# A change to a kernel

A Trainium2 kernel in Tile. Each change is traced through the code before it is run; then its result is given, and at the end why.

## The inputs

From the reference program:

~~~python
D_MODEL = 1024
BATCH = 1
SEQ = 1024
DEPTH = 1
MIX_WIDTH = D_MODEL
DIFF_WIDTH = MIX_WIDTH // 2
RET_WIDTH = MIX_WIDTH - DIFF_WIDTH
N_DIFF_HEADS = 4
DIFF_V_DIM = DIFF_WIDTH // N_DIFF_HEADS
DIFF_QK_DIM = DIFF_V_DIM // 2
N_RET_HEADS = 4
RET_V_DIM = RET_WIDTH // N_RET_HEADS
RET_QK_DIM = RET_V_DIM // 2
DIFF_QK_COLS = N_DIFF_HEADS * 2 * DIFF_QK_DIM
RET_QK_COLS = N_RET_HEADS * RET_QK_DIM
SPLIT_SIZES = (DIFF_QK_COLS, DIFF_QK_COLS, DIFF_WIDTH, RET_QK_COLS, RET_QK_COLS, RET_WIDTH, RET_WIDTH)
SPLIT_POINTS = (512, 1024, 1536, 1792, 2048, 2560)
IN_COLS = 3072
ROPE_THETA = 500000.0
ROPE_FRACTION = 4
RET_THETA = 10000.0
Q_BLOCK = 128
RET_CHUNK = 128
N_KEYS = 128
N_EXPERTS = N_KEYS * N_KEYS
PEER_HEADS = 8
PEER_TOPK = 16
PEER_KEY_DIM = 256
PEER_TOKEN_BLOCK = 128
EPS = 1e-6
kernel_name = 'hybrid_diffattn_retnet_peer_encoder'
_drawn_inputs = setup_inputs
def setup_inputs(seed: int = 0) -> dict:
    key = jax.random.key(seed)
    ks = jax.random.split(key, 16)
    f32 = jnp.float32
    nrm = jax.random.normal
    x = nrm(ks[0], (BATCH, SEQ, D_MODEL), f32)
    attn_norm_g = 1.0 + 0.02 * nrm(ks[1], (DEPTH, D_MODEL), f32)
    w_in = nrm(ks[2], (DEPTH, D_MODEL, IN_COLS), f32) * D_MODEL ** -0.5
    diff_lambda = 0.1 * nrm(ks[3], (DEPTH, 4, DIFF_QK_DIM), f32)
    diff_norm_g = 1.0 + 0.02 * nrm(ks[4], (DEPTH, DIFF_V_DIM), f32)
    gammas = 1.0 - jnp.exp2(-5.0 - jnp.arange(N_RET_HEADS, dtype=f32))
    base = jnp.log(-jnp.log(gammas))
    ret_log_decay = base[None, None, :] + 0.05 * nrm(ks[5], (DEPTH, 2, N_RET_HEADS), f32)
    ret_norm_g = 1.0 + 0.02 * nrm(ks[6], (DEPTH, N_RET_HEADS, RET_V_DIM), f32)
    w_out = nrm(ks[7], (DEPTH, MIX_WIDTH, D_MODEL), f32) * MIX_WIDTH ** -0.5
    ffn_norm_g = 1.0 + 0.02 * nrm(ks[8], (DEPTH, D_MODEL), f32)
    peer_w_query = nrm(ks[9], (DEPTH, D_MODEL, PEER_HEADS * PEER_KEY_DIM), f32) * D_MODEL ** -0.5
    peer_sub_keys = nrm(ks[10], (DEPTH, PEER_HEADS, 2, N_KEYS, PEER_KEY_DIM // 2), f32) * (PEER_KEY_DIM // 2) ** -0.5
    peer_u = nrm(ks[11], (DEPTH, N_EXPERTS, D_MODEL), f32) * D_MODEL ** -0.5
    peer_v = nrm(ks[12], (DEPTH, N_EXPERTS, D_MODEL), f32) * PEER_HEADS ** -0.5
    final_norm_g = 1.0 + 0.02 * nrm(ks[13], (D_MODEL,), f32)
    return {'x': x, 'attn_norm_g': attn_norm_g, 'w_in': w_in, 'diff_lambda': diff_lambda,
            'diff_norm_g': diff_norm_g, 'ret_log_decay': ret_log_decay, 'ret_norm_g': ret_norm_g,
            'w_out': w_out, 'ffn_norm_g': ffn_norm_g, 'peer_w_query': peer_w_query,
            'peer_sub_keys': peer_sub_keys, 'peer_u': peer_u, 'peer_v': peer_v,
            'final_norm_g': final_norm_g}
def setup_inputs(seed=0):
    import zlib
    import numpy as np
    out = dict(_drawn_inputs(seed))
    spreads = {}
    factors = {'diff_lambda': 5.582,
     'diff_norm_g': 10.19,
     'ret_norm_g': 11.058,
     'ffn_norm_g': 7.558,
     'final_norm_g': 20.765}
    for name, (base, spread) in spreads.items():
        noise = np.random.default_rng([zlib.crc32(name.encode()), seed]).standard_normal(out[name].shape)
        drawn = base * np.exp(spread * noise) if base else spread * noise
        out[name] = __import__('jax').numpy.asarray(drawn.astype(out[name].dtype))
    for name, factor in factors.items():
        out[name] = (out[name] * factor).astype(out[name].dtype)
    return out
~~~

## The kernel

This version passes the check below. Parts that the changes do not touch are left out, as marked.

~~~python
import math
from contextlib import ExitStack
import numpy as np
import concourse.bass as bass
import concourse.tile as tile
from concourse import mybir
from concourse.masks import make_identity
F32 = mybir.dt.float32
F32R = mybir.dt.float32r
I32 = mybir.dt.int32
BF16 = mybir.dt.bfloat16
U32 = mybir.dt.uint32
AF = mybir.ActivationFunctionType
ALU = mybir.AluOpType
AX = mybir.AxisListType
PSUM = bass.MemoryType.PSUM
DRAM = bass.MemoryType.DRAM
P = 128
D = 1024
T = 1024
NT = T // P
DC = D // P
EPS = 1e-6
LAMBDA_INIT = 0.8 - 0.6 * math.exp(-0.3 * 0)
HP = 16
TOPK = 16
NCAND = 80
NG = 3
SETS = {"A": list(range(NG)), "B": list(range(NG, NT))}
GB = 4
RATE = 2.0 * NG + 1
PO_BUFS = 2
GROUPS = (("rqk", 1536), ("rv", 2048), ("rg", 2560), ("dq", 0), ("dk", 512), ("dv", 1024))
def peer_layer(tc, ap, dbg=None):
    nc = tc.nc
    V, S, G, PE = nc.vector, nc.scalar, nc.gpsimd, nc.tensor
    dbg = dbg or {}
    def bc(a, shape):
        return a.to_broadcast(shape)
    def split(hi, lo, src, scale=None):
        if scale is None:
            S.activation(hi, src, AF.Copy)
            V.tensor_tensor(lo, src, hi.bitcast(F32), op=ALU.subtract)
        else:
            S.activation(hi, src, AF.Copy, scale=scale)
            V.scalar_tensor_tensor(lo, src, scale, hi.bitcast(F32), op0=ALU.mult, op1=ALU.subtract)
    def mm3(out, ah, al, bh, bl, first, last):
        PE.matmul(out, ah, bh, start=first, stop=False)
        PE.matmul(out, ah, bl, start=False, stop=False)
        PE.matmul(out, al, bh, start=False, stop=last)
    with ExitStack() as top:
        const = top.enter_context(tc.tile_pool(name="const", bufs=1))
        dram = top.enter_context(tc.tile_pool(name="dram", bufs=1, space=DRAM))
        ident = const.tile([P, P], F32, name="ident")
        make_identity(nc, ident)
        mhalf = const.tile([P, 8], F32, name="mhalf")
        V.memset(mhalf, -0.5)
        def rsqrt(out, ssq, n, tmp):
            V.tensor_scalar(tmp, ssq, 1.0 / n, EPS, op0=ALU.mult, op1=ALU.add)
            G.tensor_tensor(out, tmp, mhalf[:, : out.shape[1]], op=ALU.pow)
        qk_dr = {n_: dram.tile([4, 2, P, T], F32, name=n_ + "_dr") for n_ in ("dq", "dk")}
        v_dr = dram.tile([T, 2, 512], F32, name="v_dr")
        x1_dr = [dram.tile([P, D], F32, name=f"x1_dr{t}") for t in range(NT)]
        xn_dr = [dram.tile([P, D], F32, name=f"xn_dr{t}") for t in range(NT)]
        mixp = ExitStack()
        mx = mixp.enter_context(tc.tile_pool(name="mx", bufs=1))
        mixr = mx.tile([P, NT, 512], F32, name="mixr")
        with ExitStack() as es:
            rps = ExitStack()
            rp = rps.enter_context(tc.tile_pool(name="rp", bufs=1, side="right"))
            pa = es.enter_context(tc.tile_pool(name="pa", bufs=1))
            pw = es.enter_context(tc.tile_pool(name="pw", bufs=2))
            ps = es.enter_context(tc.tile_pool(name="pm", bufs=1, space=PSUM))
            attn_g = pa.tile([P, DC], F32, name="attn_g")
            S.dma_start(attn_g, ap["attn_g"])
            rqk = [rp.tile([P, 512], F32, name=f"rqk{t}") for t in range(NT)]
            rv = [rp.tile([P, 512], F32, name=f"rv{t}") for t in range(NT)]
            rsx = pa.tile([P, NT], F32, name="rsx")
            rsx8 = pa.tile([P, NT], F32, name="rsx8")
            tmx = pa.tile([P, NT], F32, name="tmx")
            tabs = {}
            def consts():
                for n_, w in (("cos_r", 64), ("sin_r", 64), ("cos_d", 16), ("sin_d", 16)):
                    tabs[n_] = pa.tile([P, NT, w], F32, name=n_)
                    S.dma_start(tabs[n_], ap[n_])
                lg = rp.tile([P, 8], F32, name="lg")
                S.dma_start(lg, bc(ap["ret_ld"], [P, 8]))
                dist = rp.tile([P, 2, P], F32, name="dist")
                S.dma_start(dist, ap["dist"])
                ramp = rp.tile([P, 4], F32, name="ramp")
                S.dma_start(ramp, ap["ramp"])
                ret_g = rp.tile([P, 512], F32, name="ret_g")
                S.dma_start(ret_g, bc(ap["ret_g"], [P, 512]))
                S.activation(lg, lg, AF.Exp)
                V.tensor_scalar_mul(lg, lg, -1.0)
                decT = rp.tile([P, 4, P], F32, name="decT")
                for h in range(4):
                    tb = pw.tile([P, P], F32, name="tb", bufs=1)
                    V.tensor_scalar(tb, dist[:, 1], lg[:, 4 + h:5 + h], None, op0=ALU.mult)
                    V.scalar_tensor_tensor(tb, dist[:, 0], lg[:, h:h + 1], tb, op0=ALU.mult, op1=ALU.add)
                    S.activation(decT[:, h], tb, AF.Exp)
                qkd = rp.tile([P, 4, 4], F32, name="qkd")
                for k in range(4):
                    o = 4 * (k % 2)
                    V.tensor_scalar(qkd[:, k], lg[:, o:o + 4], ramp[:, k:k + 1], None, op0=ALU.mult)
                S.activation(qkd, qkd, AF.Exp)
                cdec = rp.tile([P, 8], F32, name="cdec")
                S.activation(cdec, lg, AF.Exp, scale=float(P))
                tabs.update(ret_g=ret_g, decT=decT, qkd=qkd, cdec=cdec)
            ones = pa.tile([P, 1], F32, name="ones")
            V.memset(ones, 1.0)
            def stats(half, p):
                s = slice(4 * half, 4 * half + 4)
                V.tensor_scalar(tmx[:, s], p[:, 0, 0:4], 1.0 / D, EPS, op0=ALU.mult, op1=ALU.add)
                G.tensor_tensor(rsx[:, s], tmx[:, s], mhalf[:, 0:4], op=ALU.pow)
                V.tensor_scalar_mul(rsx8[:, s], rsx[:, s], 0.125)
            def rope(t, x, n, half, nm):
                cos, sin = tabs["cos_" + nm], tabs["sin_" + nm]
                g = x.rearrange("p (g d) -> p g d", d=64)
                w = 2 * half
                t1 = pw.tile([P, n, w], F32, name="t1" + nm)
                t2 = pw.tile([P, n, w], F32, name="t2" + nm)
                V.tensor_tensor(t1, g[:, :, 0:w], bc(cos[:, t, None, :], [P, n, w]), op=ALU.mult)
                G.tensor_tensor(t2[:, :, 0:half], g[:, :, half:w],
                                bc(sin[:, t, None, 0:half], [P, n, half]), op=ALU.mult)
                G.tensor_tensor(t2[:, :, half:w], g[:, :, 0:half],
                                bc(sin[:, t, None, half:w], [P, n, half]), op=ALU.mult)
                V.tensor_tensor(g[:, :, 0:w], t1, t2, op=ALU.add)
            def evac(nm, t, o):
                r = rsx[:, t:t + 1]
                if nm == "rqk":
                    S.activation(rqk[t][:, 0:256], o[:, 0:256], AF.Copy, scale=r)
                    S.activation(rqk[t][:, 256:512], o[:, 256:512], AF.Copy, scale=rsx8[:, t:t + 1])
                    rope(t, rqk[t], 8, 32, "r")
                elif nm == "rv":
                    S.activation(rv[t], o, AF.Copy, scale=r)
                elif nm == "rg":
                    S.activation(mixr[:, t], o, AF.Silu, scale=r)
                elif nm == "dv":
                    vs = pw.tile([P, 2, 512], F32R, name="vs")
                    split(vs[:, 0], vs[:, 1], o, r)
                    nc.sync.dma_start(v_dr[t * P:(t + 1) * P], vs.bitcast(F32))
                else:
                    qn = pw.tile([P, 512], F32, name="qn")
                    S.activation(qn, o, AF.Copy, scale=rsx8[:, t:t + 1] if nm == "dq" else r)
                    rope(t, qn, 8, 8, "d")
                    return qn
                return None
            def heads(nm, t, qn):
                p = ps.tile([P, 4, P], F32, name="tp")
                for h in range(4):
                    PE.transpose(p[:, h, :], qn[:, h * P:(h + 1) * P], ident)
                qs = pw.tile([P, 4, 2, P], F32R, name="qs")
                split(qs[:, :, 0], qs[:, :, 1], p)
                nc.sync.dma_start(qk_dr[nm].rearrange("h s p t -> p (h s) t")[:, :, t * P:(t + 1) * P],
                                  qs.rearrange("p h s t -> p (h s) t").bitcast(F32))
            st = [rp.tile([P, 4, P], F32, name=f"st{c}") for c in range(NT)]
            def retention():
                qkd, cdec, decT, ret_g = (tabs[n_] for n_ in ("qkd", "cdec", "decT", "ret_g"))
                V.memset(st[0][0:64], 0.0)
                V.memset(st[NT - 1][64:128], 0.0)
                for c in range(NT):
                    kd = pw.tile([P, 4, 2, 64], F32, name="kd")
                    k4 = rqk[c][:, 256:512].rearrange("p (h d) -> p h d", d=64)
                    for k in range(2):
                        G.tensor_tensor(kd[:, :, k, :], k4, bc(qkd[:, 2 + k, :, None], [P, 4, 64]), op=ALU.mult)
                    yield
                    u = ps.tile([P, 4, P], F32, name="ro")
                    for h in range(4):
                        PE.matmul(u[:, h, :], kd[:, h].rearrange("p s d -> p (s d)"),
                                  rv[c][:, h * P:(h + 1) * P], start=True, stop=True)
                    if c + 1 < NT:
                        S.activation(st[c + 1][0:64], u[0:64], AF.Copy)
                    if c:
                        S.activation(st[c - 1][64:128], u[64:128], AF.Copy)
                for i in range(1, NT - 1):
                    for lo, a, b, o in ((0, i, i + 1, 0), (64, NT - 1 - i, NT - 2 - i, 4)):
                        s = slice(lo, lo + 64)
                        for h in range(4):
                            V.scalar_tensor_tensor(st[b][s, h], st[a][s, h], cdec[s, o + h:o + h + 1], st[b][s, h],
# ... lines 181 to 183 left out
                for c in range(NT):
                    qd = pw.tile([P, 4, 2, 64], F32, name="qd", bufs=1)
                    q4 = rqk[c][:, 0:256].rearrange("p (h d) -> p h d", d=64)
                    for k in range(2):
                        G.tensor_tensor(qd[:, :, k, :], q4, bc(qkd[:, k, :, None], [P, 4, 64]), op=ALU.mult)
                    p = ps.tile([P, 4, P], F32, name="tp")
                    for k in range(4):
                        PE.transpose(p[:, k, :], rqk[c][:, k * P:(k + 1) * P], ident)
                    qT = pw.tile([P, 2, 2, P], F32, name="rqT", bufs=1)
                    S.activation(qT.rearrange("p a b t -> p (a b) t"), p, AF.Copy)
                    yield
                    pi = ps.tile([P, 2, 4, P], F32, name="pin")
                    for h in range(4):
                        s = slice(64 * (h % 2), 64 * (h % 2) + 64)
                        PE.matmul(pi[:, h % 2, h // 2, :], qT[s, 1, h // 2, :], qT[s, 0, h // 2, :],
                                  start=True, stop=True)
                    it = pw.tile([P, 4, P], F32, name="it", bufs=1)
                    V.tensor_tensor(it.rearrange("p (a b) t -> p b a t", b=2), pi[:, :, 0:2, :],
                                    decT.rearrange("p (a b) t -> p b a t", b=2), op=ALU.mult)
                    p = ps.tile([P, 4, P], F32, name="tp")
                    for h in range(4):
                        PE.transpose(p[:, h, :], qd[:, h].rearrange("p s d -> p (s d)"), ident)
                    qdT = pw.tile([P, 4, P], F32, name="qdT", bufs=1)
                    S.activation(qdT, p, AF.Copy)
                    yield
                    po = ps.tile([P, 4, P], F32, name="ro")
                    for h in range(4):
                        PE.matmul(po[:, h, :], it[:, h], rv[c][:, h * P:(h + 1) * P], start=True, stop=False)
                        PE.matmul(po[:, h, :], qdT[:, h], st[c][:, h], start=False, stop=True)
                    mu = pw.tile([P, 4], F32, name="mu")
                    V.reduce_sum(mu, po, axis=AX.X)
                    V.tensor_scalar_mul(mu, mu, 1.0 / P)
                    ce = pw.tile([P, 4, P], F32, name="ce")
                    V.tensor_tensor(ce, po, bc(mu[:, :, None], [P, 4, P]), op=ALU.subtract)
                    sq = pw.tile([P, 4, P], F32, name="sq", bufs=1)
                    S.activation(sq, ce, AF.Square)
                    sv = pw.tile([P, 4], F32, name="sv")
                    V.reduce_sum(sv, sq, axis=AX.X)
                    rs = pw.tile([P, 4], F32, name="rs")
                    tm = pw.tile([P, 4], F32, name="tm")
# ... lines 224 to 230 left out
            def load_x(half, squares):
                xs["h"], xs["l"] = [], []
                for c in range(DC):
                    xr = pw.tile([P, 512], F32, name="xr")
                    nc.sync.dma_start(xr, ap["xT"][c * P:(c + 1) * P, half * 512:half * 512 + 512])
                    xh = pa.tile([P, 512], F32R, name=f"xh{c}", tag=f"xh{c}")
                    xl = pa.tile([P, 512], F32R, name=f"xl{c}", tag=f"xl{c}")
                    split(xh, xl, xr, attn_g[:, c:c + 1])
                    if squares is not None:
                        sq = pw.tile([P, 512], F32, name="xsq")
                        G.tensor_tensor(sq, xr, xr, op=ALU.mult)
                        for t in range(4):
                            PE.matmul(squares[:, 0, t:t + 1], sq[:, t * P:t * P + P], ones,
                                      start=c == 0 and t == 0, stop=c == DC - 1 and t == 3)
                    xs["h"].append(xh)
                    xs["l"].append(xl)
                    yield
            order = [(1, "rqk"), (1, "rv"), (0, "rqk"), (0, "rv"), (0, "rg"), (0, "dq"), (0, "dk"), (0, "dv"),
                     (1, "rg"), (1, "dq"), (1, "dk"), (1, "dv")]
            steps, limit = 0, 26
            gidx = {n_: i for i, (n_, _) in enumerate(GROUPS)}
            ret = retention()
            credit, at_half, late = 0.0, None, []
            for gi, (half, nm) in enumerate(order):
                squares = ps.tile([P, 4, P], F32, name="ro") if gi in (0, 2) else None
                xg = iter(()) if half == at_half else load_x(half, squares)
                at_half = half
                os = [ps.tile([P, 512], F32, name="om", bufs=4) for _ in range(4)]
                for c2 in range(DC // 2):
                    for _ in range(2):
                        next(xg, None)
                    wr = pw.tile([P, 2, 512], F32, name="wr")
                    nc.sync.dma_start(wr, ap["w_in"][gidx[nm], c2])
                    wh = pw.tile([P, 2, 512], F32R, name="wh", bufs=4)
                    wl = pw.tile([P, 2, 512], F32R, name="wl", bufs=4)
# ... lines 266 to 269 left out
                    for k, tt in ks:
                        c = 2 * c2 + k
                        ts_ = slice(tt * P, tt * P + P)
                        mm3(os[tt], xs["h"][c][:, ts_], xs["l"][c][:, ts_], wh[:, k], wl[:, k], c == 0, c == DC - 1)
                    if late:
                        heads(*late.pop(0))
                    if gi >= 4:
                        credit += 1.5
                        while credit >= 1 and (gi > 8 or steps < limit):
                            credit -= 1
                            steps += 1
                            next(ret, None)
                if gi == 0:
                    consts()
                if squares is not None:
                    stats(half, squares)
                if gi == 10:
                    for _ in ret:
                        pass
                    rps.close()
                for tt in range(4):
                    t = 4 * half + tt
                    qn = evac(nm, t, os[tt])
                    if qn is not None:
                        late.append((nm, t, qn))
        kqs = ExitStack()
        pk = kqs.enter_context(tc.tile_pool(name="kq", bufs=2, side="right"))
        mixa = mixp.enter_context(tc.tile_pool(name="mxa", bufs=1)).tile([P, NT, 512], F32, name="mixa")
        wop = ExitStack()
        wo0 = wop.enter_context(tc.tile_pool(name="wo0", bufs=1))
        woh, wol = {}, {}
        def load_wo(pool, c):
            wr = wo0.tile([P, D], F32, name="wor")
            nc.sync.dma_start(wr, ap["w_out"][c * P:(c + 1) * P, :])
            woh[c] = pool.tile([P, D], F32R, name=f"woh{c}")
            wol[c] = pool.tile([P, D], F32R, name=f"wol{c}")
            split(woh[c], wol[c], wr)
        with ExitStack() as es:
            pc = es.enter_context(tc.tile_pool(name="ac", bufs=1))
            pw = es.enter_context(tc.tile_pool(name="aw", bufs=2))
            ps = es.enter_context(tc.tile_pool(name="aps", bufs=2, space=PSUM))
            lamt = pc.tile([P, 4, 64], F32, name="lamt")
            S.dma_start(lamt, bc(ap["diff_lambda"], [P, 256]).rearrange("p (a d) -> p a d", d=64))
            lpr = pc.tile([P, 2, 64], F32, name="lpr")
            l4 = lamt.rearrange("p (a b) d -> p a b d", b=2)
            V.tensor_tensor(lpr, l4[:, :, 0, :], l4[:, :, 1, :], op=ALU.mult)
            le = pc.tile([P, 2], F32, name="le")
            V.reduce_sum(le, lpr, axis=AX.X)
            S.activation(le, le, AF.Exp)
            nlam = pc.tile([P, 1], F32, name="nlam")
            V.tensor_tensor(nlam, le[:, 1:2], le[:, 0:1], op=ALU.subtract)
            V.tensor_scalar_add(nlam, nlam, -LAMBDA_INIT)
            dg = pc.tile([P, P], F32, name="dg")
            S.dma_start(dg, bc(ap["diff_g"], [P, P]))
            V.tensor_scalar_mul(dg, dg, 1.0 - LAMBDA_INIT)
            ah = [pc.tile([P, 4, 512], F32R, name=f"ah{k}", tag=f"ah{k}") for k in range(2)]
            al = [pc.tile([P, 4, 512], F32R, name=f"al{k}", tag=f"al{k}") for k in range(2)]
            kq, rc = {}, {}
            def load_kq(h):
                kt = pk.tile([P, 2, 2, T], F32R, name="kt")
                vt = pw.tile([P, 2, NT, P], F32R, name="vt")
                qt = pk.tile([P, 2, T], F32R, name="qt")
                k_dr = qk_dr["dk"][h].rearrange("s (m d) t -> d m s t", m=2)
                q_dr = qk_dr["dq"][h].rearrange("s (m d) t -> s d m t", m=2)
                for u in range(2):
                    s = slice(64 * u, 64 * u + 64)
                    nc.sync.dma_start(qt[s].bitcast(F32), q_dr[u])
                    for m in range(2):
                        nc.sync.dma_start(kt[s, m].bitcast(F32), k_dr[:, m])
                for u in range(2):
                    nc.sync.dma_start(vt[:, u].bitcast(F32), v_dr.rearrange("(t p) s c -> p s t c", p=P)[:, u, :, h * P:(h + 1) * P])
                kq[h] = kt, qt, vt
            def scores(h, g, t):
                kt, qt, _ = kq[h]
                tk = slice(g * 512 + t * P, g * 512 + t * P + P)
                if t == 0:
                    rc[h, g] = pw.tile([P, 4], F32, name="rcs", bufs=3)
                e, sm = [], []
                for m in range(2):
                    pq = ps.tile([P, T], F32, name="scp")
                    for k in range(2):
                        ks = slice(512 * k, 512 * k + 512)
                        for r in range(2):
                            PE.matmul(pq[:, ks], qt[:, m, tk], kt[:, m, r, ks], start=r == 0, stop=r == 1)
                    mxv = pw.tile([P, 1], F32, name="mxv", bufs=6)
                    V.tensor_reduce(mxv, pq, AX.X, ALU.max, negate=True)
                    em = pw.tile([P, T], F32, name="em", bufs=6)
                    se = pw.tile([P, 1], F32, name="se", bufs=6)
                    S.activation(em, pq, AF.Exp, bias=mxv, accum_out=se)
                    e.append(em)
                    sm.append(se)
                return e, sm
            def combine(h, g, t, e, sm):
                cf = pw.tile([P, 1], F32, name="cf", bufs=4)
                V.reciprocal(rc[h, g][:, t:t + 1], sm[0])
                V.reciprocal(cf, sm[1])
                V.scalar_tensor_tensor(cf, cf, sm[0], nlam, op0=ALU.mult, op1=ALU.mult)
                if t % 2:
                    V.scalar_tensor_tensor(e[0], e[1], cf, e[0], op0=ALU.mult, op1=ALU.add)
                else:
                    S.activation(e[1], e[1], AF.Copy, scale=cf)
                    G.tensor_tensor(e[0], e[0], e[1], op=ALU.add)
                return e[0]
            def turn(t, aa):
                tk = slice(t * P, t * P + P)
                for k in range(2):
                    p = ps.tile([P, 4, P], F32, name="trp", bufs=3)
                    for j in range(4):
                        PE.transpose(p[:, j, :], aa[:, (4 * k + j) * P:(4 * k + j + 1) * P], ident)
                    split(ah[k][:, :, tk], al[k][:, :, tk], p)
            def values(h):
                vt = kq[h][2]
                po = ps.tile([P, 512], F32, name="avp", bufs=1)
                for j in range(NT):
                    mm3(po, vt[:, 0, j], vt[:, 1, j], ah[j // 4][:, j % 4], al[j // 4][:, j % 4],
                        j == 0, j == NT - 1)
                oT = pw.tile([P, 512], F32, name="oT")
                S.activation(oT, po, AF.Copy)
                return oT
            def norm(h, g, oT):
                p = ps.tile([P, 4, P], F32, name="avp", bufs=1)
                for t in range(4):
                    PE.transpose(p[:, t, :], oT[:, t * P:t * P + P], ident)
                at = pw.tile([P, 4, P], F32, name="at")
                V.tensor_tensor(at, p, bc(rc[h, g][:, :, None], [P, 4, P]), op=ALU.mult)
                sq = pw.tile([P, 4, P], F32, name="asq")
                S.activation(sq, at, AF.Square)
                sv = pw.tile([P, 4], F32, name="asv")
                V.reduce_sum(sv, sq, axis=AX.X)
                rs = pw.tile([P, 4], F32, name="ars")
                tm = pw.tile([P, 4], F32, name="atm")
                rsqrt(rs, sv, P, tm)
                G.tensor_tensor(at, at, bc(rs[:, :, None], [P, 4, P]), op=ALU.mult)
                G.tensor_tensor(mixa[:, 4 * g:4 * g + 4, h * P:(h + 1) * P], at,
                                bc(dg[:, None, :], [P, 4, P]), op=ALU.mult)
            units = [(h, g, t) for h in range(4) for g in range(2) for t in range(4)]
            load_kq(0)
            sc, aas = {}, {}
            done, oT = None, None
            for u in range(-2, len(units)):
                if u + 2 < len(units):
                    sc[u + 2] = scores(*units[u + 2])
                if u >= 0:
                    h, g, t = units[u]
                    if g == 0 and t == 1 and h < 3:
                        load_kq(h + 1)
                    if u >= 20 and u % 4 == 0:
                        load_wo(wo0, (u - 20) // 4)
                    if oT is not None:
                        norm(*done, oT)
                        oT = None
                    if t == 0 and u:
                        done = units[u - 1][:2]
                        oT = values(done[0])
# ... lines 424 to 426 left out
            norm(3, 1, values(3))
        kqs.close()
        if "mix" in dbg:
            for t in range(NT):
                nc.sync.dma_start(dbg["mix"][t * P:(t + 1) * P, 0:512], mixa[:, t])
                nc.sync.dma_start(dbg["mix"][t * P:(t + 1) * P, 512:1024], mixr[:, t])
        nB = len(SETS["B"])
        wB = nB * P
        px = top.enter_context(tc.tile_pool(name="px", bufs=1, side="right"))
        nT = {"B": [px.tile([P, DC, wB], F32R, name=n_) for n_ in ("nThB", "nTlB")]}
        def turned(ps, nm, i, xn, tag):
            hs = slice(i * P, i * P + P)
            for k in range(2):
                p = ps.tile([P, 4, P], F32, name=tag)
                for j in range(4):
                    PE.transpose(p[:, j, :], xn[:, (4 * k + j) * P:(4 * k + j + 1) * P], ident)
                split(nT[nm][0][:, 4 * k:4 * k + 4, hs], nT[nm][1][:, 4 * k:4 * k + 4, hs], p)
        with ExitStack() as es:
            pc = es.enter_context(tc.tile_pool(name="oc", bufs=1))
            pw = es.enter_context(tc.tile_pool(name="ow", bufs=2))
            ps = es.enter_context(tc.tile_pool(name="ops", bufs=2, space=PSUM))
            ffn_g = pc.tile([P, D], F32, name="ffn_g")
# ... lines 449 to 452 left out
            def mixed(t):
                mh = pw.tile([P, DC, P], F32R, name="mh")
                ml = pw.tile([P, DC, P], F32R, name="ml")
                for k, m in enumerate((mixa, mixr)):
                    p = ps.tile([P, 4, P], F32, name="otp")
                    for j in range(4):
                        PE.transpose(p[:, j, :], m[:, t, j * P:(j + 1) * P], ident)
                    split(mh[:, 4 * k:4 * k + 4], ml[:, 4 * k:4 * k + 4], p)
                return mh, ml
            def project(nm, t, mh, ml):
                xt = pw.tile([P, D], F32, name="xres")
                S.dma_start(xt, ap["x"][t * P:(t + 1) * P, :])
                for k in range(2):
                    ks = slice(512 * k, 512 * k + 512)
                    o = ps.tile([P, 512], F32, name="oop", bufs=4)
                    for c in range(DC):
                        mm3(o, mh[:, c], ml[:, c], woh[c][:, ks], wol[c][:, ks], c == 0, c == DC - 1)
                    V.tensor_tensor(xt[:, ks], o, xt[:, ks], op=ALU.add)
                nc.sync.dma_start(x1_dr[t], xt)
                sv = pw.tile([P, 1], F32, name="osv")
                xn = pw.tile([P, D], F32, name="xn")
                S.activation(xn, xt, AF.Square, accum_out=sv)
                rs = pw.tile([P, 1], F32, name="ors")
                tm = pw.tile([P, 1], F32, name="otm")
                rsqrt(rs, sv, D, tm)
                V.scalar_tensor_tensor(xn, xt, rs, ffn_g, op0=ALU.mult, op1=ALU.mult)
                if nm == "A":
                    nc.sync.dma_start(xn_dr[t], xn)
                if "x1" in dbg:
                    nc.sync.dma_start(dbg["x1"][t * P:(t + 1) * P, :], xt)
                    nc.sync.dma_start(dbg["xn"][t * P:(t + 1) * P, :], xn)
                return xn
            ms = mixed(todo[0][2])
            last = None
            for u, (nm, i, t) in enumerate(todo):
                nxt = mixed(todo[u + 1][2]) if u + 1 < len(todo) else None
                xn = project(nm, t, *ms)
                if last is not None and last[0] == "B":
                    turned(ps, *last, "otp")
                last = nm, i, xn
# ... lines 493 to 496 left out
        mixp.close()
        selp = {nm: ExitStack() for nm in ("A", "B")}
        sel = {}
        for nm in ("A", "B"):
            pool = selp[nm].enter_context(tc.tile_pool(name="sel" + nm, bufs=1))
            sel[nm] = [pool.tile([P, len(SETS[nm]), 8, TOPK], F32, name=f"sel{nm}{k}") for k in range(3)]
        def experts(nm, pw, ps, wb, pq_bufs, sc_bufs):
            n = len(SETS[nm])
            parts = 1 if n <= 4 else 2
            w = n * P // parts
            iot = pw.tile([P, TOPK, TOPK], BF16, name="iot", bufs=1)
            G.iota(iot, pattern=[[1, TOPK], [0, TOPK]], base=0, channel_multiplier=0,
                   allow_small_or_imprecise_dtypes=True)
            def top16(vals, idxs, s, n, nm):
                V.max(vals[:, 0:8], s)
                V.max_index(idxs[:, 0:8], vals[:, 0:8], s)
                s2 = pw.tile([P, n], F32, name="s2" + nm)
                V.match_replace(s2, vals[:, 0:8], s, -3.4e38)
                V.max(vals[:, 8:16], s2)
                V.max_index(idxs[:, 8:16], vals[:, 8:16], s2)
            def pairs(tv):
                cs = pw.tile([P, n, NCAND], F32, name="cs")
                V.tensor_tensor(cs[:, :, 0:16], bc(tv[:, :, 0, 0:1], [P, n, 16]), tv[:, :, 1, :], op=ALU.add)
                G.tensor_tensor(cs[:, :, 16:72].rearrange("p n (r w) -> p n r w", w=8),
                                bc(tv[:, :, 0, 1:8, None], [P, n, 7, 8]),
                                bc(tv[:, :, 1, None, 0:8], [P, n, 7, 8]), op=ALU.add)
                V.tensor_tensor(cs[:, :, 72:80], tv[:, :, 0, 8:16], bc(tv[:, :, 1, 0:1], [P, n, 8]), op=ALU.add)
                return cs
            def choose(h, cs, ti):
                tif = pw.tile([P, n, 2, TOPK], BF16, name="tif")
                V.tensor_copy(tif.rearrange("p n a k -> p (n a k)"), ti.rearrange("p n a k -> p (n a k)"))
                bv = pw.tile([P, n, TOPK], F32, name="bv")
                bp = pw.tile([P, n, TOPK], U32, name="bp")
# ... lines 530 to 532 left out
                r8 = pw.tile([P, n, TOPK], U32, name="r8")
                V.tensor_scalar(f(r8), f(bp), 3, None, op0=ALU.logical_shift_right)
                ex = pw.tile([P, n, TOPK], F32, name="ex")
                V.tensor_scalar(f(ex), f(bp), 72.0, 0.0, op0=ALU.subtract, op1=ALU.max)
                tw = pw.tile([P, n, TOPK], F32, name="tw")
                V.tensor_scalar(f(tw), f(r8), 1.0, 0.0, op0=ALU.subtract, op1=ALU.max)
                row = pw.tile([P, n, TOPK], BF16, name="row")
                V.tensor_tensor(f(row), f(tw), f(ex), op=ALU.add)
                tc_ = pw.tile([P, n, TOPK], F32, name="tc_")
                V.scalar_tensor_tensor(f(tc_), f(r8), 2.0, f(r8), op0=ALU.is_ge, op1=ALU.mult)
                V.scalar_tensor_tensor(f(tc_), f(tc_), -8.0, f(bp), op0=ALU.mult, op1=ALU.add)
                col = pw.tile([P, n, TOPK], BF16, name="col")
                V.tensor_tensor(f(col), f(tc_), f(ex), op=ALU.subtract)
                sh = [P, n, TOPK, TOPK]
                for a, pl in ((0, row), (1, col)):
                    eq = pw.tile(sh, BF16, name="eq")
# ... lines 549 to 554 left out
                be = pw.tile([P, n, TOPK], F32, name="be")
                V.tensor_tensor(be, bv, bc(bv[:, :, 0:1], [P, n, TOPK]), op=ALU.subtract)
                S.activation(be, be, AF.Exp)
                sm = pw.tile([P, n], F32, name="gsm")
# ... lines 559 to 561 left out
            def query(hp):
                wr = pw.tile([P, 9, P], F32, name="wqr", bufs=wb)
                nc.sync.dma_start(wr, ap["wq"][hp])
                wh = pw.tile([P, 9, P], F32R, name="wqh", bufs=wb)
                wl = pw.tile([P, 9, P], F32R, name="wql", bufs=wb)
                S.activation(wh, wr, AF.Copy)
                G.tensor_tensor(wl, wr, wh.bitcast(F32), op=ALU.subtract)
                qh = pw.tile([P, n * P], F32R, name="pqh")
                ql = pw.tile([P, n * P], F32R, name="pql")
                for r in range(parts):
                    cs_ = slice(r * w, r * w + w)
                    pq = ps.tile([P, w], F32, name="pq", bufs=pq_bufs)
                    for c in range(DC):
# ... lines 575 to 578 left out
            for hp in range(HP):
                if hp % 2 == 0:
                    tv = pw.tile([P, n, 2, TOPK], F32, name="tv")
                    ti = pw.tile([P, n, 2, TOPK], U32, name="ti")
                qh, ql, wh, wl = cur
                if wb > 1:
                    cur = query(hp + 1) if hp + 1 < HP else None
                yield
                sc = ps.tile([P, n, P], F32, name="psc", bufs=sc_bufs)
                for t in range(n):
                    s = slice(t * P, t * P + P)
                    mm3(sc[:, t], qh[:, s], ql[:, s], wh[:, 8], wl[:, 8], True, True)
                if wb == 1 and hp + 1 < HP:
                    cur = query(hp + 1)
                for t in range(n):
# ... lines 594 to 600 left out
        with ExitStack() as es:
            pw = es.enter_context(tc.tile_pool(name="sw", bufs=2))
            ps = es.enter_context(tc.tile_pool(name="sps", bufs=2, space=PSUM))
            for _ in experts("B", pw, ps, 2, 3, 2):
                pass
        g_dr = dram.tile([P, P, wB], F32, name="g_dr")
        with ExitStack() as es:
            pc = es.enter_context(tc.tile_pool(name="gc", bufs=1))
            pw = es.enter_context(tc.tile_pool(name="gw", bufs=2))
            ps = es.enter_context(tc.tile_pool(name="gps", bufs=2, space=PSUM))
            iop = pc.tile([P, P, 8], BF16, name="iop")
            G.iota(iop, pattern=[[1, P], [0, 8]], base=0, channel_multiplier=0, allow_small_or_imprecise_dtypes=True)
            for i in range(nB):
                pT = ps.tile([P, 3, P], F32, name="gtp")
                for k in range(3):
                    PE.transpose(pT[:, k], sel["B"][k][:, i].rearrange("p h k -> p (h k)"), ident)
                kT = pw.tile([P, 2, P], BF16, name="kT", bufs=1)
                V.tensor_copy(kT, pT[:, 0:2])
                gT = pw.tile([P, P], F32, name="gT", bufs=1)
                V.tensor_copy(gT, pT[:, 2])
                stg = pw.tile([P, P, P], F32, name="stg")
                for q in range(0, P, 8):
                    oh = []
                    for k in range(2):
                        o8 = pw.tile([P, P, 8], BF16, name=f"oh{k}")
                        V.tensor_tensor(o8, iop, bc(kT[:, k, None, q:q + 8], [P, P, 8]), op=ALU.is_equal)
                        oh.append(o8.rearrange("p n t -> p t n"))
                    bo = pw.tile([P, 8, P], F32, name="bo")
                    S.activation(bo, oh[1], AF.Copy)
                    ao = pw.tile([P, 8, P], F32, name="ao")
                    if q // 8 % 5:
                        G.tensor_tensor(ao, oh[0], bc(gT[:, q:q + 8, None], [P, 8, P]), op=ALU.mult)
                    else:
                        for j in range(8):
                            S.activation(ao[:, j], oh[0][:, j], AF.Copy, scale=gT[:, q + j:q + j + 1])
                    for u in range(0, 8, 4):
                        pg = ps.tile([P, 4, P], F32, name="pg", bufs=5)
# ... lines 638 to 640 left out
                        if u:
                            V.tensor_copy(dst, src)
                        else:
                            S.activation(dst, src, AF.Copy)
                for k in range(2):
                    nc.sync.dma_start(g_dr.rearrange("a b t -> b a t")[:, 64 * k:64 * k + 64, i * P:(i + 1) * P],
                                      stg[:, 64 * k:64 * k + 64])
        selp["B"].close()
        top.push(selp["A"])
        pools = {}
        def tail(t, o):
            gp = pools["gp"]
            x1 = gp.tile([P, D], F32, name="x1f")
            nc.sync.dma_start(x1, x1_dr[t])
            V.tensor_tensor(x1, x1, o, op=ALU.add)
            y = gp.tile([P, D], F32, name="junk")
            sv = gp.tile([P, 1], F32, name="fsv", bufs=2)
            S.activation(y, x1, AF.Square, accum_out=sv)
            rs = gp.tile([P, 1], F32, name="frs", bufs=2)
            tm = gp.tile([P, 1], F32, name="ftm", bufs=2)
            rsqrt(rs, sv, D, tm)
            V.scalar_tensor_tensor(x1, x1, rs, pools["fin_g"], op0=ALU.mult, op1=ALU.mult)
            nc.sync.dma_start(ap["y"][t * P:(t + 1) * P, :], x1)
        def gather_tiles(ps):
            with tc.tile_pool(name="se", bufs=1, side="right") as pe:
                n = len(SETS["A"])
                nT["A"] = [pe.tile([P, DC, n * P], F32R, name=n_) for n_ in ("nThA", "nTlA")]
                for i, t in enumerate(SETS["A"]):
                    xn = pe.tile([P, D], F32, name="xna")
                    nc.sync.dma_start(xn, xn_dr[t])
                    turned(ps, "A", i, xn, "ea")
                    yield 2
                for _ in experts("A", pe, ps, 1, 1, 1):
                    yield 6
            if "ea" in dbg:
                for nm in ("A",):
                    for i, t in enumerate(SETS[nm]):
                        for k, o in enumerate(("ea", "eb", "gate")):
                            nc.sync.dma_start(dbg[o][t * P:(t + 1) * P, :],
                                              sel[nm][k][:, i].rearrange("p h k -> p (h k)"))
            gp = pools["gp"] = top.enter_context(tc.tile_pool(name="gp", bufs=1, side="right"))
            pools["fin_g"] = gp.tile([P, D], F32, name="fin_g")
            S.dma_start(pools["fin_g"], bc(ap["fin_g"], [P, D]))
            def rows(table, idx):
                u = gp.tile([P, D], F32, name="rows", bufs=6)
                G.indirect_dma_start(out=u, out_offset=None, in_=table,
                                     in_offset=bass.IndirectOffsetOnAxis(ap=idx, axis=0))
                return u
            for i, t in enumerate(SETS["A"]):
                xn = gp.tile([P, D], F32, name="xng")
                nc.sync.dma_start(xn, xn_dr[t])
                ei, ej, gt = [s[:, i].rearrange("p h k -> p (h k)") for s in sel["A"]]
                idx = gp.tile([P, P], I32, name="idx")
                V.scalar_tensor_tensor(idx, ei, float(P), ej, op0=ALU.mult, op1=ALU.add)
                act = gp.tile([P, P], F32, name="act")
                for k in range(P):
                    u = rows(ap["peer_u"], idx[:, k:k + 1])
                    junk = gp.tile([P, D], F32, name="junk")
# ... lines 699 to 703 left out
                o = gp.tile([P, D], F32, name="gacc")
                for k in range(P):
                    v = rows(ap["peer_v"], idx[:, k:k + 1])
                    if k:
                        V.scalar_tensor_tensor(o, v, act[:, k:k + 1], o, op0=ALU.mult, op1=ALU.add)
                    else:
                        V.tensor_scalar(o, v, act[:, 0:1], None, op0=ALU.mult)
                    yield 1
                tail(t, o)
        with ExitStack() as es:
            pc = es.enter_context(tc.tile_pool(name="dc", bufs=1))
            pd = es.enter_context(tc.tile_pool(name="dw", bufs=2))
            ps = es.enter_context(tc.tile_pool(name="dps", bufs=1, space=PSUM))
            nh, nl = nT["B"]
            parts = 1 if nB <= 4 else 2
            w = wB // parts
            acc = [pc.tile([P, D], F32, name=f"acc{i}") for i in range(nB)]
            gen = gather_tiles(ps)
            due = [0.0]
            def gathers(n):
                due[0] += n
                while due[0] >= 1:
                    c = next(gen, None)
                    if c is None:
                        break
                    due[0] -= c
            def down(a):
                ur = pd.tile([P, DC, P], F32, name="ur")
                nc.sync.dma_start(ur, ap["ut"][a])
                uh = pd.tile([P, DC, P], F32R, name="uh")
                ul = pd.tile([P, DC, P], F32R, name="ul")
                S.activation(uh, ur, AF.Copy)
                G.tensor_tensor(ul, ur, uh.bitcast(F32), op=ALU.subtract)
                gt = pd.tile([P, wB], F32, name="gt")
                nc.sync.dma_start(gt, g_dr[a])
                hf = pd.tile([P, wB], F32, name="hf", bufs=1)
                for r in range(parts):
                    cs = slice(r * w, r * w + w)
                    pa = ps.tile([P, w], F32, name="pa", bufs=3)
                    for c in range(DC):
# ... lines 744 to 746 left out
                hh = pd.tile([P, wB], F32R, name="hh", bufs=GB + 1)
                hl = pd.tile([P, wB], F32R, name="hl", bufs=GB + 1)
                split(hh, hl, gt)
                return hh, hl
            def up(g, hs):
                for k in range(2):
                    ks = slice(512 * k, 512 * k + 512)
                    vs = []
                    for i in range(GB):
                        vr = pd.tile([P, 512], F32, name="vr")
                        a = g * GB + i
                        nc.sync.dma_start(vr, ap["peer_v"][a * P:(a + 1) * P, ks])
                        vh = pd.tile([P, 512], F32R, name="vh", bufs=GB + 2)
                        vl = pd.tile([P, 512], F32R, name="vl", bufs=GB + 2)
# ... lines 761 to 763 left out
                    for t in range(nB):
                        ts_ = slice(t * P, t * P + P)
                        po = ps.tile([P, 512], F32, name="po", bufs=PO_BUFS)
                        for i in range(GB):
                            mm3(po, hs[i][0][:, ts_], hs[i][1][:, ts_], vs[i][0], vs[i][1], i == 0, i == GB - 1)
                        if g:
                            V.tensor_tensor(acc[t][:, ks], po, acc[t][:, ks], op=ALU.add)
                        else:
                            V.tensor_copy(acc[t][:, ks], po)
                    gathers(RATE * GB / 4)
            hs = []
            for a in range(P):
                hs.append(down(a))
                gathers(RATE / 2)
                if a and a % GB == 0:
                    up(a // GB - 1, hs[:GB])
                    hs = hs[GB:]
# ... lines 781 to 785 left out
def host(inputs):
# ... lines 787 to 793 left out
    def table(inv):
        a = (pos[:, None] * inv[None, :]).astype(np.float64)
        c, s = np.cos(a), np.sin(a)
        r = [np.concatenate([c, c], 1), np.concatenate([-s, s], 1)]
        return [np.ascontiguousarray(m.astype(np.float32).reshape(NT, P, -1).transpose(1, 0, 2)) for m in r]
    cos_d, sin_d = table(inv_d)
    cos_r, sin_r = table(inv_r)
# ... lines 801 to 817 left out
def kernel(**inputs):
    import concourse.bacc as _bacc
    from concourse.bass_utils import run_bass_kernel_spmd as _run
    nc = _bacc.Bacc("TRN2", target_bir_lowering=False, num_devices=1)
    arrays = host(inputs)
    ap = {n: nc.dram_tensor(n, a.shape, mybir.dt.from_np(a.dtype), kind="ExternalInput").ap()
          for n, a in arrays.items()}
    ap["y"] = nc.dram_tensor("out_0_dram", (T, D), F32, kind="ExternalOutput").ap()
    with tile.TileContext(nc) as tc:
        peer_layer(tc, ap)
    r = _run(nc, [arrays], core_ids=[0])
    return np.asarray(r.results[0]["out_0_dram"]).reshape(1, T, D)
~~~

## The check

Each version is built for the chip and then run in the instruction-level simulator with its race detector on. The run must end, and the outputs must be finite and agree with the reference within bounds. A version can fail by a data race, a semaphore race, a deadlock, NaN or inf, wrong values, a read of memory that it has not written, or a refusal by the build. The simulator fills memory that was never written with NaN and refuses most reads of bytes that still belong to an earlier tile. Tile gives a tile its slot at its first write; tiles of one tag take their slots in the order in which the code first writes them, while other ready work may be reordered; a deadlock over slots is found when the kernel is built. The race detector takes semaphore waits and drains, with what follows from them, as order. Queue order serves between TensorE's matmuls and transposes, except in the row-tile case below; on another engine it does not order a compute instruction's write after an earlier compute instruction's read, whatever the distance. It also counts as data races, when nothing orders them, two engines on one PSUM bank and 32-partition quadrant, reads included; two matmuls from different row tiles of one tiling mode into one bank and quadrant; and two Pool instructions in which different Q7 cores both read or both write the same 16 partitions, the cores being counted from each operand's start partition. A wait on an engine's compute instruction covers its earlier compute instructions. Most reads of SBUF or PSUM bytes last written under another tensor's name are refused, padding included.

## Change 1, to the kernel above

~~~diff
--- before.py
+++ after.py
@@ -65,6 +65,21 @@
         mixp = ExitStack()
         mx = mixp.enter_context(tc.tile_pool(name="mx", bufs=1))
         mixr = mx.tile([P, NT, 512], F32, name="mixr")
+        kq = {}
+        def load_kq(h):
+            kt = pk.tile([P, 2, 2, T], F32R, name="kt")
+            qt = [pk.tile([P, 2, 512], F32R, name=f"qt{g}") for g in range(2)]
+            k_dr = qk_dr["dk"][h].rearrange("s (m d) t -> d m s t", m=2)
+            q_dr = qk_dr["dq"][h].rearrange("s (m d) t -> s d m t", m=2)
+            for u in range(2):
+                s = slice(64 * u, 64 * u + 64)
+                for m in range(2):
+                    nc.sync.dma_start(kt[s, m].bitcast(F32), k_dr[:, m])
+            for g in range(2):
+                for u in range(2):
+                    s = slice(64 * u, 64 * u + 64)
+                    nc.sync.dma_start(qt[g][s].bitcast(F32), q_dr[u][:, :, g * 512:g * 512 + 512])
+            kq[h] = kt, qt
         with ExitStack() as es:
             rps = ExitStack()
             rp = rps.enter_context(tc.tile_pool(name="rp", bufs=1, side="right"))
@@ -245,14 +260,13 @@
                     xs["h"].append(xh)
                     xs["l"].append(xl)
                     yield
-            order = [(1, "rqk"), (1, "rv"), (0, "rqk"), (0, "rv"), (0, "rg"), (0, "dq"), (0, "dk"), (0, "dv"),
-                     (1, "rg"), (1, "dq"), (1, "dk"), (1, "dv")]
-            steps, limit = 0, 26
+            order = [(1, "rqk"), (1, "rv"), (1, "rg"), (0, "rqk"), (0, "rv"), (0, "rg"), (0, "dq"), (0, "dk"), (0, "dv"),
+                     (1, "dk"), (1, "dq"), (1, "dv")]
             gidx = {n_: i for i, (n_, _) in enumerate(GROUPS)}
             ret = retention()
             credit, at_half, late = 0.0, None, []
             for gi, (half, nm) in enumerate(order):
-                squares = ps.tile([P, 4, P], F32, name="ro") if gi in (0, 2) else None
+                squares = ps.tile([P, 4, P], F32, name="ro") if gi in (0, 3) else None
                 xg = iter(()) if half == at_half else load_x(half, squares)
                 at_half = half
                 os = [ps.tile([P, 512], F32, name="om", bufs=4) for _ in range(4)]
@@ -273,11 +287,10 @@
                         mm3(os[tt], xs["h"][c][:, ts_], xs["l"][c][:, ts_], wh[:, k], wl[:, k], c == 0, c == DC - 1)
                     if late:
                         heads(*late.pop(0))
-                    if gi >= 4:
-                        credit += 1.5
-                        while credit >= 1 and (gi > 8 or steps < limit):
+                    if gi >= 5:
+                        credit += 1.5 if gi > 5 else 1.0
+                        while credit >= 1:
                             credit -= 1
-                            steps += 1
                             next(ret, None)
                 if gi == 0:
                     consts()
@@ -287,13 +300,14 @@
                     for _ in ret:
                         pass
                     rps.close()
+                    kqs = ExitStack()
+                    pk = kqs.enter_context(tc.tile_pool(name="kq", bufs=2, side="right"))
+                    load_kq(0)
                 for tt in range(4):
                     t = 4 * half + tt
                     qn = evac(nm, t, os[tt])
                     if qn is not None:
                         late.append((nm, t, qn))
-        kqs = ExitStack()
-        pk = kqs.enter_context(tc.tile_pool(name="kq", bufs=2, side="right"))
         mixa = mixp.enter_context(tc.tile_pool(name="mxa", bufs=1)).tile([P, NT, 512], F32, name="mixa")
         wop = ExitStack()
         wo0 = wop.enter_context(tc.tile_pool(name="wo0", bufs=1))
@@ -324,24 +338,15 @@
             V.tensor_scalar_mul(dg, dg, 1.0 - LAMBDA_INIT)
             ah = [pc.tile([P, 4, 512], F32R, name=f"ah{k}", tag=f"ah{k}") for k in range(2)]
             al = [pc.tile([P, 4, 512], F32R, name=f"al{k}", tag=f"al{k}") for k in range(2)]
-            kq, rc = {}, {}
-            def load_kq(h):
-                kt = pk.tile([P, 2, 2, T], F32R, name="kt")
-                vt = pw.tile([P, 2, NT, P], F32R, name="vt")
-                qt = pk.tile([P, 2, T], F32R, name="qt")
-                k_dr = qk_dr["dk"][h].rearrange("s (m d) t -> d m s t", m=2)
-                q_dr = qk_dr["dq"][h].rearrange("s (m d) t -> s d m t", m=2)
+            vts, rc = {}, {}
+            def load_v(h):
+                vts[h] = pw.tile([P, 2, NT, P], F32R, name="vt")
                 for u in range(2):
-                    s = slice(64 * u, 64 * u + 64)
-                    nc.sync.dma_start(qt[s].bitcast(F32), q_dr[u])
-                    for m in range(2):
-                        nc.sync.dma_start(kt[s, m].bitcast(F32), k_dr[:, m])
-                for u in range(2):
-                    nc.sync.dma_start(vt[:, u].bitcast(F32), v_dr.rearrange("(t p) s c -> p s t c", p=P)[:, u, :, h * P:(h + 1) * P])
-                kq[h] = kt, qt, vt
+                    nc.sync.dma_start(vts[h][:, u].bitcast(F32),
+                                      v_dr.rearrange("(t p) s c -> p s t c", p=P)[:, u, :, h * P:(h + 1) * P])
             def scores(h, g, t):
-                kt, qt, _ = kq[h]
-                tk = slice(g * 512 + t * P, g * 512 + t * P + P)
+                kt, qt = kq[h][0], kq[h][1][g]
+                tk = slice(t * P, t * P + P)
                 if t == 0:
                     rc[h, g] = pw.tile([P, 4], F32, name="rcs", bufs=3)
                 e, sm = [], []
@@ -378,7 +383,7 @@
                         PE.transpose(p[:, j, :], aa[:, (4 * k + j) * P:(4 * k + j + 1) * P], ident)
                     split(ah[k][:, :, tk], al[k][:, :, tk], p)
             def values(h):
-                vt = kq[h][2]
+                vt = vts[h]
                 po = ps.tile([P, 512], F32, name="avp", bufs=1)
                 for j in range(NT):
                     mm3(po, vt[:, 0, j], vt[:, 1, j], ah[j // 4][:, j % 4], al[j // 4][:, j % 4],
@@ -403,7 +408,7 @@
                 G.tensor_tensor(mixa[:, 4 * g:4 * g + 4, h * P:(h + 1) * P], at,
                                 bc(dg[:, None, :], [P, 4, P]), op=ALU.mult)
             units = [(h, g, t) for h in range(4) for g in range(2) for t in range(4)]
-            load_kq(0)
+            load_v(0)
             sc, aas = {}, {}
             done, oT = None, None
             for u in range(-2, len(units)):
@@ -413,6 +418,7 @@
                     h, g, t = units[u]
                     if g == 0 and t == 1 and h < 3:
                         load_kq(h + 1)
+                        load_v(h + 1)
                     if u >= 20 and u % 4 == 0:
                         load_wo(wo0, (u - 20) // 4)
                     if oT is not None:
~~~

### Trace

1. Hunks in order.
 - a. `kq` and `load_kq` move to the top. `qt` becomes two tiles `qt0`, `qt1` of [P, 2, 512]. The K loads come first, then Q per `g`. `vt` leaves the function.
 - b. `order` is rearranged, and `limit` and `steps` vanish from the setup.
 - c. `squares` is made at gi 0 and 3 (tag `ro`).
 - d. Retention stepping starts at gi 5, with credit 1.0 there and 1.5 later, and no limit.
 - e. At gi 10, after `rps.close()`, pool `kq` opens on the right side and `load_kq(0)` is called. The later opening is removed.
 - f. `load_v` and `vts` replace the V part. `scores` indexes `kq[h][1][g]` with a local `tk`.
 - g. `values` reads `vts[h]`.
 - h. `load_v(0)` replaces `load_kq(0)` before the attention loop, and `load_v(h + 1)` follows `load_kq(h + 1)`.

2. The new order by index: 0 (1,rqk), 1 (1,rv), 2 (1,rg), 3 (0,rqk), 4 (0,rv), 5 (0,rg), 6 (0,dq), 7 (0,dk), 8 (0,dv), 9 (1,dk), 10 (1,dq), 11 (1,dv). That is all twelve pairs, none repeated. `half` changes at gi 0, 3 and 9, so `load_x` runs there, and `squares` is made at 0 and 3. `stats(1, ...)` writes `rsx[:, 4:8]` at gi 0 and `stats(0, ...)` writes `rsx[:, 0:4]` at gi 3, each before the first `evac` of its half. At gi 9 the x tiles are reloaded with `squares` None and the statistics persist. This closes.

3. Does `squares` collide with retention on tag `ro`, which has one buffer? Retention first runs at gi 5, and the gi 3 squares are consumed by `stats` at the end of gi 3. The uses follow in program order, one after another.

4. Does retention read anything too early? Its first part needs `rqk[c]` and `rv[c]`. Half 1 is written at gi 0 and 1, half 0 at gi 3 and 4, all before gi 5. Its constants come from `consts()` at gi 0. During gi 5 the credit gives one step per c2, four in all, and each of the first eight yields belongs to the `kd` loop. So at the end of gi 5 only c = 0..3 has been touched, in the state part. `mixr` for half 0 is written by the `rg` evac at the end of gi 5 and for half 1 at gi 2. The final use of `mixr` is in left-out lines, but any step after `kd` comes at gi 6 or later, when both halves exist. The removed `limit` protected half 1 of `rg`, formerly at gi 8, and that need is gone.

5. Is the drain of `ret` at gi 10 compatible with `rps.close()`? `for _ in ret: pass` exhausts the generator first, so all tracing on `rqk`, `rv`, `st`, `decT` ends before the close. The evacs that follow, (1,dq) and (1,dv), use `qn`, `vs`, `tabs["cos_d"]` and `tabs["sin_d"]`, which live in `pw` and `pa`. No reader of `rp` is left.

6. Space for `kq` beside `pa` and `pw`. `kt` is 2·2·1024·4 = 16384 bytes, and `qt0` and `qt1` are 2·512·4 = 4096 each. Together that is 24576, and with two buffers 49152. The closed `rp` held `rqk` 8·2048 = 16384, `rv` 16384, `st` 16384, `decT` 2048, `ret_g` 2048 and `dist` 1024, already 54272. The new pool fits in the vacated region. In the attention phase the sum of `qt` bytes is unchanged (8192 per buffer) and `vt` remains in `pw`.

7. Names: `pk` is a local of `peer_layer` assigned at gi 10, and `load_kq` looks it up at call time. `kqs` is likewise assigned before `kqs.close()`. `kq` is no longer reset by `kq, rc = {}, {}`, so `kq[0]` survives. These close.

8. Are the DRAM bytes that `load_kq(0)` reads written by then? The K part reads `qk_dr["dk"][0]` over all T. Writes to it come from `heads("dk", t, ...)`:
 - (0,dk) evacuates at the end of gi 7, so t = 0..3 are popped from `late` in the c2 loop of gi 8, one per c2, four in total.
 - (1,dk) evacuates at the end of gi 9, so t = 4..7 are popped in gi 10, c2 = 0..3.
 The block `if gi == 10:` comes after that c2 loop, so all of K has been written in program order. K closes.

9. The Q part reads `q_dr[u][:, :, g * 512:g * 512 + 512]` for g = 0 and g = 1. Writes of `qk_dr["dq"]`:
 - (0,dq) evacuates at the end of gi 6 and its heads run in gi 7, columns 0..511. So g = 0 is written.
 - (1,dq) is gi 10 itself. In the loop body the order is the c2 loop, then `if gi == 10: ... load_kq(0)`, and only then `for tt in range(4): ... qn = evac(nm, t, os[tt])` and `late.append(...)`. The `heads` calls for t = 4..7 are made in gi 11, c2 = 0..3.
 So when `load_kq(0)` is traced with g = 1, columns 512..1023 of `qk_dr["dq"]` have no earlier writer.

10. Could Tile still order the later write before this read? Dependencies follow the order of the code: this pair is a read followed by a write, so the write by `heads("dq", 4..7)` waits for the load, never the reverse. The split into `qt0` and `qt1` separates what `scores` depends on, but both DMAs are issued inside the same call. Nothing reloads `qt1` for h = 0: the only other calls are `load_kq(h + 1)` for h = 0..2, giving heads 1, 2 and 3.

11. Could those columns hold data from elsewhere? `qk_dr` is a dram tile of [4, 2, P, T] in a `bufs=1` pool, and its only writer is `heads`. Columns 512..1023 of head 0 are therefore never-written bytes at the load. If they were let through, they would be NaN. `scores(0, 1, t)` would multiply them into `pq`, and `mixa[:, 4:8, 0:P]` would follow.

12. Remaining places. `load_v(0)` is called after the whole loop, so `v_dr` is complete. `load_kq(h + 1)` for h ≥ 0 also follows gi 11. `tk = slice(t * P, t * P + P)` with t = 0..3 covers the 512 columns of `qt[g]`, matching the former g·512 + t·P. Matmul operands keep [128, 128] and N = 512, so they stay within one bank. `vt` has two buffers and is loaded for h + 1 at unit (h, 0, 1). `values(h - 1)` is called at t = 0 of unit (h, 0, 0), before that load reuses the older buffer.

13. Weighing: reordering, retention pacing, pool space and the V split all close. The load of Q's second half for head 0 precedes its producer in program order on every schedule, so the fault is certain. It is met at the DMA that reads those DRAM bytes, before any score is computed. The expected report is a read of memory never written, with NaN in the outputs as the less likely label for the same fault.

Verdict before the run: it reads memory that it has not written, or goes out of bounds (chance of passing: 3 in 100).

### Result

The version produced NaN or inf.

~~~text
NonfiniteError: dq_dr_67 has 65536 nan elements, 100%
~~~

## Trying a fix

Step 9 found this fault. The 65536 NaN elements of `dq_dr_67` are 64 · 2 · 512, one `u` of the `g = 1` load. A repair must trace head 0's second Q load after the gi 11 `heads`; beside `load_v(0)` keeps the earlier K and first Q loads.

~~~diff
--- before.py
+++ after.py
@@ -67,18 +67,20 @@
         mixr = mx.tile([P, NT, 512], F32, name="mixr")
         kq = {}
-        def load_kq(h):
+        def load_q(h, g):
+            q_dr = qk_dr["dq"][h].rearrange("s (m d) t -> s d m t", m=2)
+            for u in range(2):
+                s = slice(64 * u, 64 * u + 64)
+                nc.sync.dma_start(kq[h][1][g][s].bitcast(F32), q_dr[u][:, :, g * 512:g * 512 + 512])
+        def load_kq(h, gs=(0, 1)):
             kt = pk.tile([P, 2, 2, T], F32R, name="kt")
             qt = [pk.tile([P, 2, 512], F32R, name=f"qt{g}") for g in range(2)]
             k_dr = qk_dr["dk"][h].rearrange("s (m d) t -> d m s t", m=2)
-            q_dr = qk_dr["dq"][h].rearrange("s (m d) t -> s d m t", m=2)
             for u in range(2):
                 s = slice(64 * u, 64 * u + 64)
                 for m in range(2):
                     nc.sync.dma_start(kt[s, m].bitcast(F32), k_dr[:, m])
-            for g in range(2):
-                for u in range(2):
-                    s = slice(64 * u, 64 * u + 64)
-                    nc.sync.dma_start(qt[g][s].bitcast(F32), q_dr[u][:, :, g * 512:g * 512 + 512])
             kq[h] = kt, qt
+            for g in gs:
+                load_q(h, g)
         with ExitStack() as es:
             rps = ExitStack()
@@ -303,5 +305,5 @@
                     kqs = ExitStack()
                     pk = kqs.enter_context(tc.tile_pool(name="kq", bufs=2, side="right"))
-                    load_kq(0)
+                    load_kq(0, (0,))
                 for tt in range(4):
                     t = 4 * half + tt
@@ -409,4 +411,5 @@
                                 bc(dg[:, None, :], [P, 4, P]), op=ALU.mult)
             units = [(h, g, t) for h in range(4) for g in range(2) for t in range(4)]
+            load_q(0, 1)
             load_v(0)
             sc, aas = {}, {}
~~~

The four `heads` calls of gi 11 now precede `load_q(0, 1)` in the code, so Tile makes the load wait for their writes, and `scores(0, 1, t)` waits for the load. `qt1` of head 0 is still first written before that of head 1, so the two slots keep their order and the pool stays at 49152 bytes. What remains is a second fault that the NaN hid, likely around the left-out lines, which is a small risk. Chance of passing: 88 in 100.

The patched version passed the check.

The run confirms that the later call supplies written columns; the patched version was not run on a chip. The patch cures the fault: the load now follows the gi 11 `heads` stores. It gives up issuing head 0's second Q load at gi 10. Another place is gi 11, between its c2 loop and its `evac` calls. The left-out lines that the forecast suspected showed no second fault.

## Why change 1 failed

The deciding rule is the check's own: memory that was never written holds NaN, and DRAM is included. Tile takes dependencies in the order of the code, so it cannot place a writer traced later in front of a read. Before the change, `load_kq(0)` stood after the whole group loop, behind every `heads` call.

A chip would be harmed too (not run). The code traces the load ahead of its producer and never reloads `qt1` for head 0, so queries 512..1023 would use whatever DRAM held. The Trainium skill's page "DMA: Bandwidth & Descriptors" leaves ordering to completion semaphores, and none here makes this read wait for the store.

The trace in hindsight. Step 9 decided it; steps 10 and 11 hold as well, since nothing orders the writes of those columns before the load or reloads `qt1` for head 0.

Step 13 is false in "The expected report is a read of memory never written, with NaN in the outputs as the less likely label": the run reported NaN, found in `dq_dr_67` itself. The counts of step 6, 49152 bytes for `kq` and 54272 for the listed `rp` tiles, hold on a recount, and so do the four `heads` calls per group.

The pass of the patched version settles the doubts on retention pacing, the pool opened at gi 10, the K loads and the V split for the simulator, since it keeps them all together. No run tested one of them alone. Step 4's statement on the final `mixr` use touches left-out lines.

To carry over. When a load is moved to an earlier place in the code, find for each slice it reads where the writer is traced, which for a producer deferred through a list such as `late` is where the list is popped. A tile split in two lets one half be loaded before the other half's producer is traced only if the two loads are placed separately.
